# A change to a kernel

A Trainium2 kernel in Tile. Each change is traced through the code before it is run; then its result is given, and at the end why.

## The inputs

From the reference program:

~~~python
D_MODEL = 1024
BATCH = 1
SEQ = 2048
DEPTH = 1
GRID_W = 64
HEAD_DIM = 64
NA_HEADS = D_MODEL // 256
NA_WIDTH = NA_HEADS * HEAD_DIM
NA_KR_MAX = 8
NA_KC = 16
MLA_HEADS = D_MODEL // 128
MLA_NOPE = 64
MLA_ROPE = 32
MLA_V = 64
MLA_Q_RANK = 384
MLA_KV_RANK = 256
MLA_WIDTH = MLA_HEADS * MLA_V
ROPE_THETA = 10000.0
Q_BLOCK = 128
CONV_WIDTH = D_MODEL // 4
CONV_K = 3
D_MIX = NA_WIDTH + MLA_WIDTH + CONV_WIDTH
D_IN = 3 * NA_WIDTH + MLA_Q_RANK + MLA_KV_RANK + MLA_ROPE + 3 * CONV_WIDTH
OUT_GROUPS = D_MIX // HEAD_DIM
D_FF = -(-8 * D_MODEL // (3 * 256)) * 256
EPS = 1e-6
kernel_name = 'hybrid_na_mla_shortconv_encoder'
_drawn_inputs = setup_inputs
def setup_inputs(seed: int = 0) -> dict:
    key = jax.random.key(seed)
    ks = jax.random.split(key, 24)
    f32 = jnp.float32
    def dense(k, shape, fan_in, mult=1.0):
        return jax.random.normal(k, shape, f32) * (mult * fan_in ** -0.5)
    def gain(k, shape):
        return 1.0 + 0.05 * jax.random.normal(k, shape, f32)
    def small(k, shape, s):
        return s * jax.random.normal(k, shape, f32)
    L = DEPTH
    return {
        'x': jax.random.normal(ks[0], (BATCH, SEQ, D_MODEL), f32),
        'c': jax.random.normal(ks[1], (BATCH, D_MODEL), f32),
        'positions': jnp.broadcast_to(jnp.arange(SEQ, dtype=jnp.int32), (BATCH, SEQ)),
        'norm1_g': gain(ks[2], (L, D_MODEL)),
        'norm2_g': gain(ks[3], (L, D_MODEL)),
        'w_ada': dense(ks[4], (L, D_MODEL, 6 * D_MODEL), D_MODEL, 0.5),
        'b_ada': small(ks[5], (L, 6 * D_MODEL), 0.02),
        'w_in': dense(ks[6], (L, D_MODEL, D_IN), D_MODEL),
        'na_q_g': gain(ks[7], (L, HEAD_DIM)),
        'na_k_g': gain(ks[8], (L, HEAD_DIM)),
        'na_rpb': small(ks[9], (L, NA_HEADS, 2 * NA_KR_MAX - 1, 2 * NA_KC - 1), 0.05),
        'mla_q_a_g': gain(ks[10], (L, MLA_Q_RANK)),
        'mla_kv_a_g': gain(ks[11], (L, MLA_KV_RANK)),
        'mla_w_uq': dense(ks[12], (L, MLA_Q_RANK, MLA_HEADS * (MLA_NOPE + MLA_ROPE)), MLA_Q_RANK),
        'mla_w_ukv': dense(ks[13], (L, MLA_KV_RANK, MLA_HEADS * (MLA_NOPE + MLA_V)), MLA_KV_RANK),
        'mla_qn_g': gain(ks[14], (L, MLA_NOPE)),
        'mla_kn_g': gain(ks[15], (L, MLA_NOPE)),
        'mla_qr_g': gain(ks[16], (L, MLA_ROPE)),
        'mla_kr_g': gain(ks[17], (L, MLA_ROPE)),
        'conv_w': dense(ks[18], (L, CONV_K, CONV_WIDTH), CONV_K),
        'conv_b': small(ks[19], (L, CONV_WIDTH), 0.02),
        'out_norm_g': gain(ks[20], (L, D_MIX)),
        'w_out': dense(ks[21], (L, D_MIX, D_MODEL), D_MIX),
        'w_gu': dense(ks[22], (L, D_MODEL, 2 * D_FF), D_MODEL),
        'w_down': dense(ks[23], (L, D_FF, D_MODEL), D_FF),
    }
def setup_inputs(seed=0):
    import zlib
    import numpy as np
    out = dict(_drawn_inputs(seed))
    spreads = {}
    factors = {'norm1_g': 3.715,
     'norm2_g': 4.034,
     'na_q_g': 8.0,
     'na_k_g': 8.0,
     'na_rpb': 8.0,
     'mla_q_a_g': 8.0,
     'mla_kv_a_g': 5.076,
     'mla_qn_g': 8.0,
     'mla_kn_g': 8.0,
     'mla_qr_g': 8.0,
     'mla_kr_g': 8.0,
     'conv_b': 64.0,
     'out_norm_g': 4.079}
    for name, (base, spread) in spreads.items():
        noise = np.random.default_rng([zlib.crc32(name.encode()), seed]).standard_normal(out[name].shape)
        drawn = base * np.exp(spread * noise) if base else spread * noise
        out[name] = __import__('jax').numpy.asarray(drawn.astype(out[name].dtype))
    for name, factor in factors.items():
        out[name] = (out[name] * factor).astype(out[name].dtype)
    return out
~~~

## The kernel

This version passes the check below. Parts that the changes do not touch are left out, as marked.

~~~python
import math
from collections import deque
from contextlib import ExitStack
from functools import partial
import numpy as np
import concourse.bass as bass
import concourse.tile as tile
from concourse import mybir
from concourse.masks import make_identity
from concourse._compat import with_exitstack
F32 = mybir.dt.float32
F32R = mybir.dt.float32r
# ... lines 13 to 18 left out
PSUM = bass.MemoryType.PSUM
DRAM = bass.MemoryType.DRAM
P = 128
T = 2048
D = 1024
KD = D // P
CH = 512
NCH = T // CH
NTT = CH // P
HD = 64
NAH = 4
MH = 8
NOPE = 64
ROPE = 32
QKD = NOPE + ROPE
QR = 384
KVR = 256
FF = 2816
NFF = FF // P
EPS = 1e-6
GW = 64
# ... lines 40 to 55 left out
RWIN = [(0, 11), (4, 15), (12, 15), (20, 12)]
# ... lines 57 to 68 left out
def encoder_trunk(ctx: ExitStack, tc: tile.TileContext, x, cols, pos, inv, rg, ind, sel, b_ada, w_ada, w_adat, crow, w_in, w_conv3,
# ... lines 70 to 72 left out
    dma = nc.sync.dma_start
    const = ctx.enter_context(tc.tile_pool(name="const", bufs=1))
    dram = ctx.enter_context(tc.tile_pool(name="dram", bufs=1, space=DRAM))
    def scratch(shape, name):
        return dram.tile(shape, F32, name=name)
# ... lines 78 to 88 left out
    ident = const.tile([P, P], F32, name="ident")
# ... lines 90 to 100 left out
    a2 = const.tile([P, KD], F32, name="a2")
    b2 = const.tile([P, KD], F32, name="b2")
    g1b = const.tile([P, D], F32, name="g1b")
    g2b = const.tile([P, D], F32, name="g2b")
# ... lines 105 to 111 left out
    with ExitStack() as c1:
        mk = lambda name, bufs, **kw: c1.enter_context(tc.tile_pool(name=name, bufs=bufs, reuse_waits="tile", **kw))
# ... lines 114 to 123 left out
        wh = mk("wh", 3)
        lat = mk("lat", 2)
        ev = mk("ev", 2)
# ... lines 127 to 131 left out
            return banks["tp"].tile([P, CH], F32, name="tp")
# ... lines 133 to 172 left out
            def put():
                ps = bank_tp()
                pe.matmul(ps, ones_f, st["acc"], start=True, stop=True)
                v.tensor_tensor(out=dst[:, js], in0=dst[:, js], in1=ps, op=ALU.add)
            return [partial(load, k0) for k0 in range(0, KD, 2)] + [lambda: None, lambda: None, put]
        NT = T // P
# ... lines 179 to 220 left out
        def split_w(raw, kk, n, eng=v):
            hi = wh.tile([P, 2, CH], F32R, name="whi")
            lo = wh.tile([P, 2, CH], F32R, name="wlo")
# ... lines 224 to 227 left out
        raws = []
        def load_raw(parts):
            raw = wr.tile([P, 2, CH], F32, name="raw")
# ... lines 231 to 234 left out
        stream, loaded, split, taken = [], [], [], [0]
# ... lines 236 to 243 left out
        def weights_next():
            i = taken[0]
            taken[0] += 1
            load_upto(i + 5)
            split_upto(i + 3)
            return split[i]
        side, slow, rare, ticks = deque(), deque(), deque(), [0]
# ... lines 251 to 261 left out
        def tok_major(ps, hT, nk, n, k, hi, lo):
# ... lines 263 to 266 left out
            for t in range(NTT):
                sl = slice(t * P, (t + 1) * P)
# ... lines 269 to 275 left out
        def steps(nk):
            ks = [0] + list(range(nk % 2 or 2, nk + 1, 2))
            return [(a, b - a) for a, b in zip(ks, ks[1:])]
        def proj(hT, nk, n, before=None):
            ps = [bank_mm() for _ in range(NTT)]
            for k0, kk in steps(nk):
                hi, lo = weights_next()
# ... lines 283 to 293 left out
        def split_scaled(tp, hi, lo, gcol, w=P):
# ... lines 295 to 298 left out
        def load_x(c, t, xt):
            xx = xp.tile([P, D], F32, name="xx")
# ... lines 301 to 315 left out
        def modulate(tp, hT, f, eng, scalar=False):
            th = hp.tile([P, CH], F32R, name="hh")
            tl = hp.tile([P, CH], F32R, name="hl")
            s.activation(th, tp, AF.Identity, scale=a1[:, f:f + 1], bias=b1[:, f:f + 1])
            hf = junkp.tile([P, CH], F32, name="hf", bufs=2)
# ... lines 321 to 326 left out
        def p_cq(c, ps, then=None):
            cq = tm.tile([P, NTT, QR], F32, name="cq")
            ss = small.tile([P, NTT], F32, name="ssq")
# ... lines 330 to 335 left out
            rs = small.tile([P, NTT], F32, name="rsq")
# ... lines 337 to 340 left out
        def t_cq(c, cq, cqT):
            def flip(k):
                tp = transposes(lambda t: cq[:, t, k * P:(k + 1) * P], P)
                th = latq.tile([P, CH], F32R, name="cqh")
# ... lines 345 to 349 left out
        def p_ckv(c, hT):
            ps = proj(hT, KD, NKV)
            ckv = tm.tile([P, NTT, NKV], F32, name="ckv")
            ss = small.tile([P, 2 * NTT], F32, name="ssk")
            for t in range(NTT):
# ... lines 355 to 357 left out
                s.activation(junk[:, KVR:NKV], ckv[:, t, KVR:], AF.Square,
                             accum_out=ss[:, NTT + t:NTT + t + 1])
            rs = small.tile([P, 2 * NTT], F32, name="rsk")
# ... lines 361 to 374 left out
        def t_ckv(c, a, ckvT):
            ckv, kr = a
            csl = slice(c * CH, (c + 1) * CH)
            def flip(k):
                tp = transposes(lambda t: ckv[:, t, k * P:(k + 1) * P], P)
                th = lat.tile([P, CH], F32R, name="ckh")
# ... lines 381 to 392 left out
        def heads_norm(ps):
            qk = tm.tile([P, NTT, CH], F32, name="qk")
            ss = small.tile([P, NTT, 8], F32, name="ssn")
# ... lines 396 to 400 left out
            rs = small.tile([P, NTT, 8], F32, name="rsn")
# ... lines 402 to 409 left out
        def t_nqk(c, qk):
            csl = slice(c * CH, (c + 1) * CH)
# ... lines 412 to 419 left out
                    tg = junkp.tile([P, CH], F32, name="hf", bufs=2)
# ... lines 421 to 428 left out
        def p_nv(c, hT):
            csl = slice(c * CH, (c + 1) * CH)
# ... lines 431 to 438 left out
        def feat_major(ps, hT, k, hi, lo):
            first, last = k == 0, k == KD - 1
            th, tl = hT[k]
            for i in range(3):
                sl = slice(i * P, (i + 1) * P)
# ... lines 444 to 446 left out
        def p_conv(c, hT, j):
            ps = [bank_mm() for _ in range(3)]
            for k0 in range(0, KD, 2):
                hi, lo = weights_next()
# ... lines 451 to 455 left out
            gc = junkp.tile([P, CH], F32, name="hf", bufs=2)
            s.activation(gc, ps[2], AF.Copy)
            return gc
        def conv(c, j, ps, gc=None):
            tok0 = c * CH
            ut = cv.tile([P, CH + 4], F32, name="ut")
            gb = cv.tile([P, CH + 2], F32, name="gb")
# ... lines 463 to 488 left out
        def p_uq(c, cqT, grp):
            ps = proj(cqT, QR // P, QR)
            ss = small.tile([P, 2, NTT * 4], F32, name="ssu")
# ... lines 492 to 504 left out
            rs = small.tile([P, 2, NTT * 4], F32, name="rsu")
# ... lines 506 to 521 left out
        def t_uq(c, a, grp):
            qn, qrr = a
            csl = slice(c * CH, (c + 1) * CH)
# ... lines 525 to 544 left out
        def t_kn(c, kn):
            csl = slice(c * CH, (c + 1) * CH)
# ... lines 547 to 566 left out
        for k0 in range(0, KD, 2):
# ... lines 568 to 586 left out
        with ExitStack() as c0:
            for name, n in (("tp", 1), ("mm", 7)):
                banks[name] = c0.enter_context(tc.tile_pool(name=name + "0", bufs=n, reuse_waits="tile", space=PSUM))
# ... lines 590 to 632 left out
        banks.update(tp=mk("ptp", 2, space=PSUM), mm=mk("pmm", 6, space=PSUM))
# ... lines 634 to 645 left out
        with tc.manual_schedule(engines={ET.PE, ET.SP}):
            for c in range(NCH):
# ... lines 648 to 655 left out
                if not lastc:
                    xn, hn = [], []
# ... lines 658 to 692 left out
    c4 = ctx.enter_context(ExitStack())
    mk4 = lambda name, bufs, **kw: c4.enter_context(tc.tile_pool(name=name, bufs=bufs, reuse_waits="tile", **kw))
    with ExitStack() as c3:
        mk3 = lambda name, bufs, **kw: c3.enter_context(tc.tile_pool(name=name, bufs=bufs, reuse_waits="tile", **kw))
# ... lines 697 to 699 left out
        def load_head(h):
# ... lines 701 to 703 left out
            kh = hd.tile([QKD + 1, T], F32R, name="kh")
            kl = hd.tile([QKD, T], F32R, name="kl")
            vt = hd.tile([P, T // P, HD], F32, name="vt")
            ns, rs = slice(h * NOPE, (h + 1) * NOPE), slice(h * ROPE, (h + 1) * ROPE)
# ... lines 708 to 718 left out
        def max_step(h, qc, j, mx):
            qh, _, kh = heads[h][:3]
            t, i = j // 2, j % 2
            qs = qh[:QKD, qc * CH + t * P:qc * CH + (t + 1) * P]
            ps = pmx.tile([P, 2, CH], F32, name="ps")
# ... lines 724 to 731 left out
        with ExitStack() as c2:
            mk = lambda name, bufs, **kw: c2.enter_context(tc.tile_pool(name=name, bufs=bufs, reuse_waits="tile", **kw))
# ... lines 734 to 743 left out
            bias, nqs, vts, ots = {}, {}, {}, {}
# ... lines 745 to 747 left out
            def load_keys(i, c):
                csl = slice(c * CH, (c + 1) * CH)
                for e in range(2):
                    dma(nks[i][e * HD:(e + 1) * HD, :, csl].bitcast(F32), heads_of((nkhd, nkld)[i], c * CH, CH))
            def load_unit(r, cg):
                r0, nr = RWIN[r]
# ... lines 754 to 759 left out
                rows = nvt.rearrange("(r q) d -> q r d", q=GW)[c0:c0 + wc]
# ... lines 761 to 771 left out
            def scores(r, cg, h):
                r0, nr = RWIN[r]
# ... lines 774 to 777 left out
                for i in range(2):
                    kw = nks[i][:, h].rearrange("p (r q) -> p r q", q=GW)[:, r0:r0 + nr, c0:c0 + wc]
# ... lines 780 to 793 left out
            def flip(r, cg, h, pr):
                kt = kts(r, cg)
                tp = pst.tile([P, CH], F32, name="tp")
                for j, (o, n) in enumerate(kt):
                    pe.transpose(out=tp[:n, j * P:(j + 1) * P], in_=pr[:, o:o + n], identity=ident)
                pt = nw.tile([P, 4, P], F32, name="pt", bufs=4)
                n0 = kt[0][1]
                nf = sum(1 for _, n in kt if n == n0)
                s.activation(pt[:n0, :nf], tp[:n0, :nf * P].rearrange("p (j q) -> p j q", q=P), AF.Copy)
                if nf < len(kt):
                    n = kt[-1][1]
                    s.activation(pt[:n, nf], tp[:n, nf * P:(nf + 1) * P], AF.Copy)
                return pt
            def values(r, cg, hp, pair):
                kt = kts(r, cg)
                op = pso.tile([P, CH], F32, name="op")
                for j, (o, n) in enumerate(kt):
                    for e, pt in enumerate(pair):
                        h = 2 * hp + e
                        pe.matmul(op[e * HD:(e + 1) * HD, :P], vts[(r, cg)][:n, j, h * HD:(h + 1) * HD], pt[:n, j],
                                  start=j == 0, stop=j == len(kt) - 1, skip_group_check=True)
                if cg == 0:
                    ots[hp] = nop.tile([P, CH], F32, name=f"ot{hp}")
                s.activation(ots[hp].rearrange("p (r q) -> p r q", q=GW)[:, :, cg * 16:(cg + 1) * 16],
                             op[:, :P].rearrange("p (r q) -> p r q", q=16), AF.Copy)
                if cg == 3:
                    dma(mixT[hp * P:(hp + 1) * P, r * CH:(r + 1) * CH], ots[hp])
            units = [(r, cg, h) for r in range(4) for cg in range(4) for h in range(NAH)]
            prs, pts = {}, {}
            S1, S2 = 3, 5
            M0 = len(units) - 22
            NKA = (len(raws) - 18, len(raws) - 4)
            with tc.manual_schedule(engines={ET.SP}):
                with tc.high_priority():
                    for c in range(NCH):
                        with tc.issue_after(raws[NKA[0] + c].ins):
                            load_keys(0, c)
                    with tc.issue_after(raws[NKA[1]].ins):
                        load_bias((0, 0))
                    for c in range(2):
                        with tc.issue_after(raws[NKA[1] + c].ins):
# ... lines 835 to 838 left out
                for i in range(len(units) + S2):
# ... lines 840 to 842 left out
                            mxs[u] = new_max()
                        max_step(*u, j, mxs[u])
                    if i < len(units):
                        r, cg, h = units[i]
                        with tc.issue_after(last_store[0].ins):
                            if h == 1 and 12 <= i + 4 < len(units):
                                load_unit(*units[i + 4][:2])
                            if (r, h) == (0, 0) and 1 <= cg < 3:
                                load_keys(1, cg + 1)
                            if (r, cg, h) == (2, 0, 0):
                                load_head(0)
                        prs[i] = scores(*units[i])
                    if 0 <= i - S1 < len(units):
                        pts[i - S1] = flip(*units[i - S1], prs.pop(i - S1))
                    w = i - S2
                    if 0 <= w < len(units) and w % 2:
                        r, cg, h = units[w]
                        values(r, cg, h // 2, (pts.pop(w - 1), pts.pop(w)))
                hds.append(mk3("hdb", 1, side="right"))
# ... lines 862 to 872 stand in the diff
        mo = mk("mo", 1)
        pmi = mk("pmi", 1, space=PSUM)
        pso = mk("pso", 1, space=PSUM)
        pst = mk("pst", 2, space=PSUM)
        def tmp(dt=F32):
            return t2.tile([P, CH], dt, name="t2")
        indf = sqp.tile([P, KD * 16], F32, name="indf")
        selr = sqp.tile([48, KD * P], F32R, name="selr")
        rhl = sqp.tile([48, CH], F32R, name="rhl")
        v.memset(rhl.bitcast(F32), 0.0)
        dma(indf, ind)
        for hf in range(2):
            it = tmp()
            dma(it[:48], sel[:, hf * CH:(hf + 1) * CH])
            v.tensor_copy(selr[:, hf * CH:(hf + 1) * CH], it[:48])
        def dw_load(w, gb, row0, n, half, k0):
            hs = slice(half * CH, (half + 1) * CH)
            kk = min(2, n - k0)
            raw = dwr.tile([P, 2, CH], F32, name="draw")
            dma(raw[:, :kk], w[row0 + k0 * P:row0 + (k0 + kk) * P, hs].rearrange("(k p) n -> p k n", p=P))
            g.tensor_tensor(out=raw[:, :kk], in0=raw[:, :kk], in1=gb[:, None, hs].broadcast_to([P, kk, CH]),
                            op=ALU.mult)
# ... lines 895 to 902 stand in the diff
            lat = xnp.tile([P, NTT, CH], F32, name="xn")
            halves = lambda ap: ap.rearrange("(f p) n -> p f n", p=P)
            def load(f0):
                f1 = f0 + 2
                dma(mh_[:, f0:f1].bitcast(F32), halves(mixT[f0 * P:f1 * P, csl]))
                if 2 <= f0 < 6:
                    dma(lat[:, f0 - 2:f1 - 2], halves(mixU[(f0 - 2) * P:(f1 - 2) * P, csl]))
            load(0)
            load(6)
            st = bank()
            raws, sqs = {}, []
            order = (0, 1, 6, 7, 2, 3, 4, 5)
            def stats():
                for e in range(4):
                    f, sq = sqs.pop(0)
                    pe.matmul(st[e * 32:e * 32 + 16], indf[:, f * 16:(f + 1) * 16], sq, start=f in order[:4],
                              stop=f in order[4:], skip_group_check=True)
            for i, f in enumerate(order):
                raw = mh_[:, f].bitcast(F32)
                if 2 <= f < 6:
                    adders[f % 2].tensor_tensor(out=lat[:, f - 2], in0=raw, in1=lat[:, f - 2], op=ALU.add)
                    raw = lat[:, f - 2]
                raws[f] = raw
                sq = tmp()
                if c > 1:
                    g.tensor_tensor(out=sq, in0=raw, in1=raw, op=ALU.mult)
                else:
                    s.activation(sq, raw, AF.Square)
                sqs.append((f, sq))
                if i in (1, 3):
                    load(order[i + 3])
                if i % per == per - 1:
                    yield
                if i == 5:
                    stats()
            yield
            stats()
            yield
            v2 = tmp()
            for o in range(0, P, 32):
                v.scalar_tensor_tensor(v2[:16], st[o:o + 16], 1.0 / HD, v2[:16] if o else e2, ALU.mult, ALU.add)
            s.activation(e2, v2[:16], AF.Ln)
            r2 = tmp()
            s.activation(r2[:16], e2, AF.Exp, scale=-0.5)
            yield
            w2 = tmp()
            v.tensor_tensor(out=w2[:16], in0=r2[:16], in1=r2[:16], op=ALU.mult)
            v.scalar_tensor_tensor(w2[:16], w2[:16], -0.5, v2[:16], ALU.mult, ALU.mult)
            v.scalar_tensor_tensor(e2, w2[:16], 1.5, r2[:16], ALU.add, ALU.mult)
            s.activation(rhl[:16], e2, AF.Copy)
            v.tensor_tensor(out=rhl[32:], in0=e2, in1=rhl[:16].bitcast(F32), op=ALU.subtract)
            yield
            yield
            for f in range(KD):
                if f % bper == 0:
                    yield
                ps = bank()
                pe.matmul(ps, selr[:, f * P:(f + 1) * P], rhl, start=True, stop=True)
                vv = tmp()
                v.scalar_tensor_tensor(vv, raws[f], colt[:, C_ON + f:C_ON + f + 1], ps, ALU.mult, ALU.mult)
                s.activation(mh_[:, f], vv, AF.Copy)
                adders[f % 2].tensor_tensor(out=ml_[:, f], in0=vv, in1=mh_[:, f].bitcast(F32), op=ALU.subtract)
            res.extend((mh_[:, f], ml_[:, f]) for f in range(KD))
        NP = T // P // 2
        def gather_max(u):
            m4 = mxp.tile([P, NTT], F32, name="m4")
            v.reduce_max(m4, mxs.pop(u), axis=AX.X)
            return m4
        def put_max(u, m4):
# ... lines 972 to 974 left out
            pe.transpose(out=tp[:NTT, :P], in_=m4, identity=ident)
# ... lines 976 to 991 left out
        def sums(u, tl, stage):
# ... lines 993 to 1002 left out
            elif stage == 1:
                tl["ah"] = mo.tile([P, CH], F32R, name="ah")
                s.activation(tl["ah"], acc[:, 0], AF.Copy)
            elif stage == 2:
                tl["al"] = mo.tile([P, CH], F32R, name="al")
                g.tensor_tensor(out=tl["al"], in0=acc[:, 0], in1=tl["ah"].bitcast(F32), op=ALU.subtract)
# ... lines 1009 to 1012 left out
            else:
                s2 = ms.tile([1, CH], F32, name="s2")
                s.activation(s2, tl["sp"][:1], AF.Square, scale=math.sqrt(EPS))
                dma(s2d[h:h + 1, qc * CH:(qc + 1) * CH], s2)
        def score(u, kp):
            h, qc = u
            qh, ql, kh, kl, _ = heads[h]
            qsl = slice(qc * CH, (qc + 1) * CH)
            st = pst.tile([P, 2, CH], F32, name="st")
            for e in range(2):
                ks = slice((2 * kp + e) * P, (2 * kp + e + 1) * P)
                pe.matmul(st[:, e], kh[:, ks], qh[:, qsl], start=True, stop=False)
                pe.matmul(st[:, e], kh[:QKD, ks], ql[:, qsl], start=False, stop=False)
                pe.matmul(st[:, e], kl[:, ks], qh[:QKD, qsl], start=False, stop=True)
            return st
        def weights(u, kp, st, tl):
            p = pw.tile([P, 2, CH], F32, name="p32")
            s.activation(p, st, AF.Exp, scale=SC)
            tl["p"][kp] = p
        def add_sums(kp, tl):
            acc, p = tl["acc"], tl["p"]
            if kp:
                a = p[0] if kp == 1 else acc
                g.tensor_tensor(out=acc[:, 0], in0=a[:, 0], in1=p[kp][:, 0], op=ALU.add)
                v.tensor_tensor(out=acc[:, 1], in0=a[:, 1], in1=p[kp][:, 1], op=ALU.add)
# ... lines 1038 to 1042 left out
        with tc.manual_schedule(engines={ET.PE, ET.Activation, ET.DVE, ET.Pool}):
            for n in range(0, nslots + 6, 2):
# ... lines 1045 to 1065 left out
                if tail and u:
                    next(side, None)
# ... lines 1068 to 1073 left out
                    pv(pu, pk + 1, ptl)
                    if pk == NP - 2:
                        finish(pu, ptl)
                if u:
                    if nxt:
                        max_step(*nxt, kp + 1, mxs[nxt])
                    add_sums(kp, tl)
                    weights(u, kp + 1, score(u, kp + 1), tl)
                    if kp == 0 and ui + 1 < len(mla) and mla[ui + 1] in mxs:
                        m4 = gather_max(mla[ui + 1])
                    if kp == 2 and m4 is not None:
                        put_max(mla[ui + 1], m4)
                        m4 = None
                if prev:
                    for stage, at in enumerate((0, 2, 2, 4, 4)):
                        if kp == at:
                            sums(prev, state[prev], stage)
                            if stage == 4:
                                del state[prev]
                if ui == len(mla) - 3 and kp == NP - 2:
# ... lines 1094 to 1100 stand in the diff
                if ui == len(mla) - 1 and kp == 2 and u:
# ... lines 1102 to 1292 stand in the diff
def _bias_tables(rpb):
    rows = T // GW
    outs = []
    for rc in range(3):
        rgi = (0, 1, 3)[rc]
        for cc in range(3):
            cgi = (0, 1, 3)[cc]
            r0, nr = RWIN[rgi]
            c0, wc = CWIN[cgi]
            rq = np.arange(8)[:, None, None, None] + 8 * rgi
            cq = np.arange(16)[None, :, None, None] + 16 * cgi
            rk = np.arange(nr)[None, None, :, None] + r0
            ck = np.arange(wc)[None, None, None, :] + c0
            rs = np.clip(rq - 4, 0, rows - 8)
            cs = np.clip(cq - 8, 0, GW - 16)
            ok = (rk >= rs) & (rk < rs + 8) & (ck >= cs) & (ck < cs + 16)
            dr = np.clip(rk - rq + 7, 0, 14)
            dc = np.clip(ck - cq + 15, 0, 30)
            ok, dr, dc = np.broadcast_arrays(ok, dr, dc)
            t = np.where(ok[None], rpb[:, dr, dc], np.float32(NEG)).astype(rpb.dtype)
            outs.append(t.reshape(rpb.shape[0], 128, nr * wc).transpose(1, 0, 2).reshape(128, -1))
    return np.ascontiguousarray(np.concatenate(outs, axis=1))
# ... lines 1315 to 1320 left out
def _layout(i):
    z = {k: np.asarray(a) for k, a in i.items()}
    dup = lambda a: np.concatenate([a, a])
    rows = np.concatenate([
# ... lines 1325 to 1328 left out
    return {
        "x": z["x"][0],
        "cols": np.ascontiguousarray(rows.T),
        "pos": np.ascontiguousarray(z["positions"][0].reshape(T // P, P).T),
# ... lines 1333 to 1338 left out
        "w_adat": np.ascontiguousarray(np.concatenate([z["w_ada"][0][:, :2 * D], z["w_ada"][0][:, 3 * D:5 * D]], axis=1).T),
        "crow": z["c"],
        "w_in": z["w_in"][0][:, :1440],
        "w_conv3": z["w_in"][0][:, 1440:].reshape(D, 3, 2, P).transpose(0, 2, 1, 3).reshape(D, 6 * P),
# ... lines 1343 to 1345 left out
        "w_out": z["w_out"][0],
        "w_gu": z["w_gu"][0],
        "w_down": z["w_down"][0],
    }
def kernel(**inputs):
# ... lines 1351 to 1353 left out
    arrays, args = {}, []
    for name, a in _layout(inputs).items():
        a = np.ascontiguousarray(a)
        arrays[f"in_{name}"] = a
        args.append(nc.dram_tensor(f"in_{name}", a.shape, mybir.dt.from_np(a.dtype), kind="ExternalInput").ap())
    o = nc.dram_tensor("out_0", (T, D), F32, kind="ExternalOutput").ap()
    with tile.TileContext(nc, schedule_with_timeline_sim=True) as tc:
        encoder_trunk(tc, *args, o)
    r = run_bass_kernel_spmd(nc, [arrays], core_ids=[0])
    return r.results[0]["out_0"].reshape(1, T, D)
~~~

## The check

Each version is built for the chip and then run in the instruction-level simulator with its race detector on. The run must end, and the outputs must be finite and agree with the reference within bounds. A version can fail by a data race, a semaphore race, a deadlock, NaN or inf, wrong values, a read of memory that it has not written, or a refusal by the build. The simulator fills memory that was never written with NaN and refuses most reads of bytes that still belong to an earlier tile. Tile gives a tile its slot at its first write; tiles of one tag take their slots in the order in which the code first writes them, while other ready work may be reordered; a deadlock over slots is found when the kernel is built. The race detector takes semaphore waits and drains, with what follows from them, as order. Queue order serves between TensorE's matmuls and transposes, except in the row-tile case below; on another engine it does not order a compute instruction's write after an earlier compute instruction's read, whatever the distance. It also counts as data races, when nothing orders them, two engines on one PSUM bank and 32-partition quadrant, reads included; two matmuls from different row tiles of one tiling mode into one bank and quadrant; and two Pool instructions in which different Q7 cores both read or both write the same 16 partitions, the cores being counted from each operand's start partition. A wait on an engine's compute instruction covers its earlier compute instructions. Most reads of SBUF or PSUM bytes last written under another tensor's name are refused, padding included.

## Change 1, to the kernel above

~~~diff
--- before.py
+++ after.py
@@ -862,11 +862,12 @@
                 load_head(1)
         mk = mk3
         tTa = mk4("tTa", 1)
-        sqp = mk4("sqp", 1)
         small = mk4("small3", 4)
         t2 = mk4("t2", 6)
-        xnp = mk4("xnp", 2)
-        dwr = mk4("dwr", 3)
+        dwr = mk4("dwr", 4)
+        c5 = ctx.enter_context(ExitStack())
+        sqp = c5.enter_context(tc.tile_pool(name="sqp", bufs=1, reuse_waits="tile"))
+        xnp = c5.enter_context(tc.tile_pool(name="xnp", bufs=1, reuse_waits="tile"))
         pw = mk("pw", 6)
         acp = mk("acp", 2)
         ms = mk("ms", 1)
@@ -895,8 +896,7 @@
             return raw, kk
         def mix_in(c, pool, bank, res, adders, per, bper):
             csl = slice(c * CH, (c + 1) * CH)
-            mh_ = pool.tile([P, KD, CH], F32R, name="th")
-            ml_ = pool.tile([P, KD, CH], F32R, name="tl")
+            mh_, ml_ = pool("th"), pool("tl")
             e2 = sqp.tile([16, CH], F32, name="e2")
             g.memset(e2, EPS)
             dma(e2[4:12], s2d[:, csl])
@@ -1094,7 +1094,7 @@
                     mT = []
                     spare = pmx.tile([P, 2, CH], F32, name="ps")
                     nbank = iter(range(2 * KD))
-                    side = mix_in(0, tTa, lambda: spare[:, next(nbank) % 2], mT, (v, g), 2, 1)
+                    side = mix_in(0, lambda n: tTa.tile([P, KD, CH], F32R, name=n), lambda: spare[:, next(nbank) % 2], mT, (v, g), 2, 1)
                     next(side)
                 if tail and u:
                     next(side, None)
@@ -1102,191 +1102,309 @@
                     pre = [dw_load(w_out, g1b, 0, KD, 0, k0) for k0 in (0, 2)]
             for _ in side:
                 pass
-    mk = mk4
-    x1p = [mk("x1a", 1, side="right")]
-    wsp = mk("wsp", 3, side="right")
-    tTb = mk("tTb", 1)
-    sgp = mk("sgp", 2)
-    actp = mk("actp", 4)
-    x1p.append(mk("x1b", 1))
-    pgu = mk("pgu", 4, space=PSUM)
-    pacc = mk("pacc", 4, space=PSUM)
-    bank = lambda: pgu.tile([P, CH], F32, name="gu")
-    def dw_prep(raw, kk):
-        hi = wsp.tile([P, 2, CH], F32R, name="whi")
-        lo = wsp.tile([P, 2, CH], F32R, name="wlo")
-        s.activation(hi[:, :kk], raw[:, :kk], AF.Copy)
-        v.tensor_tensor(out=lo[:, :kk], in0=raw[:, :kk], in1=hi[:, :kk].bitcast(F32), op=ALU.subtract)
-        return hi, lo
-    def gate_load(ff, u):
-        raw = dwr.tile([P, KD, P], F32, name="draw")
-        dma(raw, w_gu[:, u * FF + ff * P:u * FF + (ff + 1) * P].rearrange("(k p) n -> p k n", p=P))
-        return (raw,)
-    def gate_prep(raw):
-        hi = wsp.tile([P, KD, P], F32R, name="whi")
-        lo = wsp.tile([P, KD, P], F32R, name="wlo")
-        s.activation(hi, raw, AF.Copy)
-        v.tensor_tensor(out=lo, in0=raw, in1=hi.bitcast(F32), op=ALU.subtract)
-        return hi, lo
-    GS = 4
-    groups = [(f0, min(GS, NFF - f0)) for f0 in range(0, NFF, GS)]
-    stream, loaded, split = [], list(pre), []
-    def rows_of(w, gb, row0, n):
+    PAIRS = NCH // 2
+    KH = KD // 2
+    mq = lambda name, bufs, **kw: c4.enter_context(tc.tile_pool(name=name, bufs=bufs, reuse_waits="tile", side="right", **kw))
+    blk = mq("blk", 1)
+    wsp = mq("wsp", 6)
+    bankp = mk4("bank", 8, space=PSUM)
+    bank = lambda: bankp.tile([P, CH], F32, name="bk")
+    x1d = scratch([T, D], "x1d")
+    h2d = scratch([D, T], "h2d")
+    actd = scratch([FF, T], "actd")
+    def split2(src, n=2):
+        out = []
+        for e in range(n):
+            w = wsp.tile([P, 2, CH], F32R, name="whl")
+            s.activation(w[:, 0], src[:, e], AF.Copy)
+            v.tensor_tensor(out=w[:, 1], in0=src[:, e], in1=w[:, 0].bitcast(F32), op=ALU.subtract)
+            out.append(w)
+        return out
+    stream, loaded, units, done = [], list(pre), [], []
+    def item(raws, load, prep, n):
+        stream.append((raws, load, prep))
+        units.extend((len(stream) - 1, e) for e in range(n))
+    def unit_split(raw, e):
+        raw, kk = raw
+        w = wsp.tile([P, 2, CH], F32R, name="whl")
+        s.activation(w[:, 0], raw[:, e], AF.Copy)
+        v.tensor_tensor(out=w[:, 1], in0=raw[:, e], in1=w[:, 0].bitcast(F32), op=ALU.subtract)
+        return w
+    def rows_of(w, gb, row0, n, half):
+        for k0 in range(0, n, 2):
+            item(1, partial(dw_load, w, gb, row0, n, half, k0), unit_split, min(2, n - k0))
+    ORDER = ("B11", "T2", "B21", "T3", "T1", "T4", "B22")
+    def gate_load(f, u):
+        raws = []
+        for kh in range(2):
+            raw = dwr.tile([P, KH, 2 * P], F32, name="draw")
+            dma(raw, w_gu[kh * KH * P:(kh + 1) * KH * P, u * FF + f * P:u * FF + (f + 2) * P].rearrange("(k p) n -> p k n", p=P))
+            raws.append(raw)
+        return {"raw": raws}
+    def gate_prep(st, e):
+        r0, r1 = st["raw"]
+        blocks = {"B11": r0[:, :, :P], "B12": r0[:, :, P:], "B21": r1[:, :, :P], "B22": r1[:, :, P:]}
+        name = ORDER[e]
+        def comb(out, a, b, op):
+            t = t2.tile([P, KH, P], F32, name="t2")
+            g.tensor_tensor(out=t, in0=a, in1=b, op=op)
+            st[out] = t
+        if name == "T2":
+            comb("T1", blocks["B12"], blocks["B11"], ALU.subtract)
+            comb("T2", blocks["B22"], st["T1"], ALU.subtract)
+        elif name == "T3":
+            comb("T3", blocks["B22"], blocks["B12"], ALU.subtract)
+        elif name == "T4":
+            comb("T4", blocks["B21"], st["T2"], ALU.subtract)
+        src = blocks.get(name)
+        if src is None:
+            src = st[name]
+        w = wsp.tile([P, 2, KH, P], F32R, name="whl")
+        s.activation(w[:, 0], src, AF.Copy)
+        v.tensor_tensor(out=w[:, 1], in0=src, in1=w[:, 0].bitcast(F32), op=ALU.subtract)
+        return w
+    def act_load(ff, c):
+        raw = dwr.tile([P, 2, CH], F32, name="draw")
+        dma(raw, actd[ff * P:(ff + 2) * P, c * CH:(c + 1) * CH].rearrange("(k p) n -> p k n", p=P))
+        return raw, 2
+    for c in range(NCH):
         for half in range(2):
-            for k0 in range(0, n, 2):
-                stream.append((dw_load, dw_prep, (w, gb, row0, n, half, k0)))
-    def early(c):
-        return 1 <= c < NCH - 1
-    for c in range(2):
-        rows_of(w_out, g1b, 0, KD)
-    for c in range(NCH):
-        for f0, n in groups:
-            if f0 + n == NFF and early(c):
-                rows_of(w_out, g1b, 0, KD)
-            for f in range(f0, f0 + n):
-                for u in range(2):
-                    stream.append((gate_load, gate_prep, (f, u)))
-            rows_of(w_down, g2b, f0 * P, n)
+            rows_of(w_out, g1b, 0, KD, half)
+    for p in range(PAIRS):
+        for f in range(0, NFF, 2):
+            for u in range(2):
+                item(2, partial(gate_load, f, u), gate_prep, 7)
+        for c in (2 * p, 2 * p + 1):
+            for half in range(2):
+                for ff in range(0, NFF, 2):
+                    item(1, partial(dw_load, w_down, g2b, ff * P, 2, half, 0), unit_split, 0)
+                    item(1, partial(act_load, ff, c), unit_split, 0)
+                    i = len(stream)
+                    units.extend((i - 2 + k, e) for e in range(2) for k in range(2))
     taken = [0]
-    def weights_next():
+    AHEAD = 3
+    def unit_next():
         i = taken[0]
         taken[0] += 1
-        while len(loaded) < min(i + 5, len(stream)):
-            ld, _, args = stream[len(loaded)]
-            loaded.append(ld(*args))
-        while len(split) < min(i + 3, len(stream)):
-            j = len(split)
-            split.append(stream[j][1](*loaded[j]))
-        return split[i]
+        li = units[i][0]
+        room = AHEAD
+        j = li + 1
+        while j < len(stream) and room >= stream[j][0]:
+            room -= stream[j][0]
+            j += 1
+        while len(loaded) < min(j, len(stream)):
+            loaded.append(stream[len(loaded)][1]())
+        while len(done) < min(i + 4, len(units)):
+            k, e = units[len(done)]
+            if k >= len(loaded):
+                break
+            done.append(stream[k][2](loaded[k], e))
+        return done[i]
     def step(side, n=1):
         for _ in range(n):
-            next(side, None)
-    def accumulate(lhs, x1, side, n_side=1, done=None):
-        n = len(lhs)
-        blocks = [(half, k0) for half in range(2) for k0 in range(0, n, 2)]
-        for i, (half, k0) in enumerate(blocks):
+            for gen in side:
+                next(gen, None)
+    def three(ps, th, tl, wh, wl, first, last):
+        pe.matmul(ps, th, wh, start=first, stop=False, skip_group_check=True)
+        pe.matmul(ps, th, wl, start=False, stop=False, skip_group_check=True)
+        pe.matmul(ps, tl, wh, start=False, stop=last, skip_group_check=True)
+    def out_proj(c, lhs, side):
+        for half in range(2):
             hs = slice(half * CH, (half + 1) * CH)
-            if k0 == 0:
-                ps = [pacc.tile([P, CH], F32, name="pa") for _ in range(NTT)]
-            hi, lo = weights_next()
-            if callable(x1) and i > 1:
-                x1 = x1()
-            for k in range(k0, min(k0 + 2, n)):
+            ps = [bank() for _ in range(NTT)]
+            xs = []
+            for k in range(KD):
+                w = unit_next()
+                if k == 2:
+                    for t in range(NTT):
+                        xx = tmp()
+                        dma(xx, x[c * CH + t * P:c * CH + (t + 1) * P, hs])
+                        xs.append(xx)
                 th, tl = lhs[k]
-                first, last = k == 0, k == n - 1
                 for t in range(NTT):
                     sl = slice(t * P, (t + 1) * P)
-                    pe.matmul(ps[t], th[:, sl], hi[:, k - k0], start=first, stop=False)
-                    pe.matmul(ps[t], th[:, sl], lo[:, k - k0], start=False, stop=False)
-                    pe.matmul(ps[t], tl[:, sl], hi[:, k - k0], start=False, stop=last)
-                step(side, n_side)
-            if k0 + 2 >= n:
-                for t in range(NTT):
-                    v.tensor_tensor(out=x1[t][:, hs], in0=x1[t][:, hs], in1=ps[t], op=ALU.add)
-                if done:
-                    done(half)
-        return x1
-    def load_x1(c):
-        x1 = []
+                    three(ps[t], th[:, sl], tl[:, sl], w[:, 0], w[:, 1], k == 0, k == KD - 1)
+                step(side)
+            for t in range(NTT):
+                v.tensor_tensor(out=xs[t], in0=xs[t], in1=ps[t], op=ALU.add)
+            for t in range(NTT):
+                dma(x1d[c * CH + t * P:c * CH + (t + 1) * P, hs], xs[t])
+        for gen in side:
+            for _ in gen:
+                pass
+    def norm2(c, name):
+        yield
+        yield
+        x1 = blk.tile([P, NTT, D], F32, name=name)
         for t in range(NTT):
-            xx = x1p[c % 2].tile([P, D], F32, name=f"x1_{t}")
-            dma(xx, x[c * CH + t * P:c * CH + (t + 1) * P, :])
-            x1.append(xx)
-        return x1
-    def norm2(x1, res):
+            dma(x1[:, t], x1d[c * CH + t * P:c * CH + (t + 1) * P, :])
+        yield
         ss = small.tile([P, NTT, 2], F32, name="ss3")
         for hf in range(2):
             for t in range(NTT):
-                s.activation(tmp(), x1[t][:, hf * CH:(hf + 1) * CH], AF.Square, accum_out=ss[:, t, hf:hf + 1])
+                s.activation(tmp(), x1[:, t, hf * CH:(hf + 1) * CH], AF.Square, accum_out=ss[:, t, hf:hf + 1])
         s1 = small.tile([P, NTT], F32, name="s13")
         v.reduce_sum(s1, ss, axis=AX.X)
         rs = small.tile([P, NTT], F32, name="rs3")
         rstd(rs, s1, NTT, 1.0 / D)
-        hh = tTa.tile([P, KD, CH], F32R, name="th")
-        hl = tTa.tile([P, KD, CH], F32R, name="tl")
-        xns = []
-        for hf in range(2):
-            xn = xnp.tile([P, NTT, CH], F32, name="xn")
-            for t in range(NTT):
-                v.tensor_scalar(xn[:, t], x1[t][:, hf * CH:(hf + 1) * CH], rs[:, t:t + 1], None, ALU.mult)
-            xns.append(xn)
+        for t in range(NTT):
+            v.tensor_scalar(x1[:, t], x1[:, t], rs[:, t:t + 1], None, ALU.mult)
         yield
         yield
         yield
-        for hf in range(2):
-            for f in range(4):
-                yield
-                tp = bank()
+        hs = []
+        for f in range(KD):
+            yield
+            tp = bank()
+            for t in range(NTT):
+                pe.transpose(out=tp[:, t * P:(t + 1) * P], in_=x1[:, t, f * P:(f + 1) * P], identity=ident)
+            h = tmp()
+            s.activation(h, tp, AF.Identity, scale=a2[:, f:f + 1], bias=b2[:, f:f + 1])
+            hs.append(h)
+            if f % 2:
+                for e in range(2):
+                    dma(h2d[(f - 1 + e) * P:(f + e) * P, c * CH:(c + 1) * CH], hs[f - 1 + e])
+    PLACE = {"A11": "th", "S2": "tl", "A12": "q0", "S3": "q1", "S1": "q2", "A22": "m0", "S4": "m1"}
+    spare = [t2]
+    def block_load(p, i, j, k):
+        a = spare[0].tile([P, CH], F32, name="t2" if spare[0] is t2 else "ev")
+        f, c = j * KH + k, 2 * p + i
+        dma(a, h2d[f * P:(f + 1) * P, c * CH:(c + 1) * CH])
+        return a
+    def put(S, op, k, src):
+        if op not in S:
+            pool = tTa if PLACE[op] in ("th", "tl") else blk
+            S[op] = pool.tile([P, 2, KH, CH], F32R, name=PLACE[op])
+        s.activation(S[op][:, 0, k], src, AF.Copy)
+        v.tensor_tensor(out=S[op][:, 1, k], in0=src, in1=S[op][:, 0, k].bitcast(F32), op=ALU.subtract)
+    def operands_early(p, S):
+        for k in range(KH):
+            a11, a12 = block_load(p, 0, 0, k), block_load(p, 0, 1, k)
+            a21, a22 = block_load(p, 1, 0, k), block_load(p, 1, 1, k)
+            put(S, "A11", k, a11)
+            put(S, "A12", k, a12)
+            g.tensor_tensor(out=a22, in0=a21, in1=a22, op=ALU.add)
+            put(S, "S1", k, a22)
+            s2 = spare[0].tile([P, CH], F32, name="t2" if p == 0 else "ev")
+            g.tensor_tensor(out=s2, in0=a22, in1=a11, op=ALU.subtract)
+            put(S, "S2", k, s2)
+            g.tensor_tensor(out=a21, in0=a11, in1=a21, op=ALU.subtract)
+            put(S, "S3", k, a21)
+            yield
+    def operands_late(p, S):
+        for k in range(KH):
+            a22, a12 = block_load(p, 1, 1, k), block_load(p, 0, 1, k)
+            put(S, "A22", k, a22)
+            for e in range(2):
+                g.tensor_tensor(out=a12, in0=a12, in1=S["S2"][:, e, k].bitcast(F32), op=ALU.subtract)
+            put(S, "S4", k, a12)
+    def gate_set(S, after):
+        def prod(ps, op, first):
+            w = unit_next()
+            for k in range(KH):
+                ks = slice(k * P, (k + 1) * P)
+                th, tl = S[op][:, 0, k], S[op][:, 1, k]
+                pe.matmul(ps, w[:, 0, k], th, start=first and k == 0, stop=False, skip_group_check=True)
+                pe.matmul(ps, w[:, 0, k], tl, start=False, stop=False, skip_group_check=True)
+                pe.matmul(ps, w[:, 1, k], th, start=False, stop=k == KH - 1, skip_group_check=True)
+        a = bank()
+        prod(a, "A11", True)
+        p1 = ev.tile([P, CH], F32, name="ev")
+        s.activation(p1, a, AF.Copy)
+        b = bank()
+        prod(b, "S2", True)
+        u2 = ev.tile([P, CH], F32, name="ev")
+        v.tensor_tensor(out=u2, in0=p1, in1=b, op=ALU.add)
+        prod(a, "A12", False)
+        after(0, 0, a)
+        prod(b, "S3", False)
+        u3 = ev.tile([P, CH], F32, name="ev")
+        v.tensor_tensor(out=u3, in0=p1, in1=b, op=ALU.add)
+        c = bank()
+        prod(c, "S1", True)
+        v.tensor_tensor(out=u3, in0=u3, in1=c, op=ALU.add)
+        after(1, 1, u3)
+        prod(b, "A22", False)
+        v.tensor_tensor(out=p1, in0=p1, in1=b, op=ALU.add)
+        after(1, 0, p1)
+        prod(c, "S4", False)
+        v.tensor_tensor(out=u2, in0=u2, in1=c, op=ALU.add)
+        after(0, 1, u2)
+    def gate_up(p, f, S):
+        gates, outs = {}, {}
+        def gate(i, j, t):
+            if (i, j) == (0, 0):
+                gates[i, j] = ev.tile([P, CH], F32, name="ev")
+            else:
+                gates[i, j] = t
+            s.activation(gates[i, j], t, AF.Silu)
+        def up(i, j, t):
+            sg = gates[i, j]
+            (v if (i, j) == (0, 0) else g).tensor_tensor(out=sg, in0=sg, in1=t, op=ALU.mult)
+            outs[i, j] = sg
+        gate_set(S, gate)
+        stores()
+        gate_set(S, up)
+        for (i, j), t in outs.items():
+            rows, csl = slice((f + j) * P, (f + j + 1) * P), slice((2 * p + i) * CH, (2 * p + i + 1) * CH)
+            pending.append((actd[rows, csl], t))
+    pending = []
+    def stores():
+        while pending:
+            dma(*pending.pop(0))
+    def down(c, half, side, n_side=1):
+        hs = slice(half * CH, (half + 1) * CH)
+        ps = [bank() for _ in range(NTT)]
+        xs = []
+        for f0 in range(0, NFF, 2):
+            for e in range(2):
+                w, a = unit_next(), unit_next()
                 for t in range(NTT):
-                    pe.transpose(out=tp[:, t * P:(t + 1) * P], in_=xns[hf][:, t, f * P:(f + 1) * P], identity=ident)
-                ff = hf * 4 + f
-                s.activation(hh[:, ff], tp, AF.Identity, scale=a2[:, ff:ff + 1], bias=b2[:, ff:ff + 1])
-                h32 = tmp()
-                v.tensor_scalar(h32, tp, a2[:, ff:ff + 1], b2[:, ff:ff + 1], ALU.mult, ALU.add)
-                (g if f % 2 else v).tensor_tensor(out=hl[:, ff], in0=h32, in1=hh[:, ff].bitcast(F32), op=ALU.subtract)
-        res.extend((hh[:, f], hl[:, f]) for f in range(KD))
-    def gate_up(h2, side):
-        for u in range(2):
-            hi, lo = weights_next()
-            ps = bank()
-            for k in range(KD):
-                th, tl = h2[k]
-                pe.matmul(ps, hi[:, k], th, start=k == 0, stop=False)
-                pe.matmul(ps, hi[:, k], tl, start=False, stop=False)
-                pe.matmul(ps, lo[:, k], th, start=False, stop=k == KD - 1)
-            if u == 0:
-                sg = sgp.tile([P, CH], F32, name="sg")
-                s.activation(sg, ps, AF.Silu)
-            else:
-                v.tensor_tensor(out=sg, in0=sg, in1=ps, op=ALU.mult)
-            step(side)
-        ah = actp.tile([P, CH], F32R, name="ah")
-        al = actp.tile([P, CH], F32R, name="al")
-        s.activation(ah, sg, AF.Copy)
-        g.tensor_tensor(out=al, in0=sg, in1=ah.bitcast(F32), op=ALU.subtract)
-        return ah, al
-    none = iter(())
+                    sl = slice(t * P, (t + 1) * P)
+                    three(ps[t], a[:, 0, sl], a[:, 1, sl], w[:, 0], w[:, 1], f0 + e == 0, f0 + e == NFF - 1)
+                step(side, n_side)
+            if f0 == 0:
+                stores()
+            if f0 == NFF - 6:
+                for t in range(NTT):
+                    xx = ev.tile([P, CH], F32, name="ev")
+                    dma(xx, x1d[c * CH + t * P:c * CH + (t + 1) * P, hs])
+                    xs.append(xx)
+        for t in range(NTT):
+            v.tensor_tensor(out=xs[t], in0=xs[t], in1=ps[t], op=ALU.add)
+            pending.append((out[c * CH + t * P:c * CH + (t + 1) * P, hs], xs[t]))
     with tc.manual_schedule(engines={ET.PE, ET.SP}):
-        x1s, mTs, h2s = {}, {0: mT}, {c: [] for c in range(NCH)}
+        mTs = {0: mT}
         def mix(c):
             mTs[c] = []
-            return mix_in(c, tTb, bank, mTs[c], (v, g), 2, 2)
-        def out_proj(c, side, n_side):
-            x1s[c] = accumulate(mTs[c], lambda: load_x1(c), side, n_side)
-            for _ in side:
-                pass
-        out_proj(0, mix(1), 1)
-        out_proj(1, norm2(x1s[0], h2s[0]), 1)
-        def store(c, half):
-            hs = slice(half * CH, (half + 1) * CH)
-            for t in range(NTT):
-                dma(out[c * CH + t * P:c * CH + (t + 1) * P, hs], x1s[c][t][:, hs])
-        for c in range(NCH):
-            x1 = x1s[c]
-            side = none
-            for f0, n in groups:
-                final = f0 + n >= NFF
-                if f0 == GS and c:
-                    for t in range(NTT):
-                        dma(out[(c - 1) * CH + t * P:(c - 1) * CH + (t + 1) * P, :], x1s[c - 1][t])
-                if f0 == GS and 2 <= c + 2 - (c > 0) < NCH:
-                    side = mix(c + 2 - (c > 0))
-                if final and early(c):
-                    for _ in side:
-                        pass
-                    out_proj(c + 1, none, 0)
-                nside = norm2(x1s[c + 1], h2s[c + 1]) if final and c + 1 < NCH else none
-                if final:
-                    for _ in side:
-                        pass
-                    step(nside)
-                acts = [gate_up(h2s[c], nside if final else side) for _ in range(n)]
-                if final:
-                    step(nside, 2)
-                accumulate(acts, x1, nside, 2,
-                           lambda half: store(c, half) if final and c == NCH - 1 else None)
-                for _ in nside:
-                    pass
+            alloc = lambda n: (tTa if c % 2 == 0 else blk).tile([P, KD, CH], F32R, name=(n if c % 2 == 0 else "m" + "hl".index(n[1]).__str__()))
+            return mix_in(c, alloc, bank, mTs[c], (v, g), 2, 2)
+        S = {}
+        out_proj(0, mTs[0], [mix(1)])
+        out_proj(1, mTs[1], [mix(2), norm2(0, "q0")])
+        out_proj(2, mTs[2], [mix(3), norm2(1, "q1")])
+        out_proj(3, mTs[3], [operands_early(0, S)])
+        c5.close()
+        ev = mk4("ev", 12)
+        spare[0] = ev
+        for p in range(PAIRS):
+            operands_late(p, S)
+            for f in range(0, NFF, 2):
+                gate_up(p, f, S)
+            last = p == PAIRS - 1
+            if not last:
+                S = {}
+                side = [norm2(2 * p + 2, "m0"), norm2(2 * p + 3, "m1")]
+                down(2 * p, 0, side[:1])
+                down(2 * p, 1, side[1:])
+                side = [operands_early(p + 1, S)]
+                down(2 * p + 1, 0, side)
+                down(2 * p + 1, 1, [])
+            else:
+                for c in (2 * p, 2 * p + 1):
+                    for half in range(2):
+                        down(c, half, [])
+        stores()
     if dbg:
         for name, ap in dbg.items():
             dma(ap, {"mixT": mixT, "s2d": s2d}[name])
~~~

### Trace

1. Hunks in order.
 - Pools: `dwr` 3 to 4 slots, `xnp` 2 to 1; `sqp` and `xnp` move into a closable stack `c5`; `t2 = mk4("t2", 6)` is unchanged.
 - `mix_in`: takes a callable for its two tiles `th`/`tl`.
 - `side = mix_in(0, lambda n: ...)`: the same tiles for chunk 0.
 - Tail: `x1a/x1b/tTb/sgp/actp/pgu/pacc` are replaced by `blk` (tags q0,q1,q2,m0,m1), `wsp` 6, `bank` 8 PSUM banks, later `ev` 12, and DRAM `x1d`, `h2d`, `actd`. The gate/up product becomes a seven-product block scheme; out projection and down projection are rewritten. SP and PE run under `tc.manual_schedule(engines={ET.PE, ET.SP})`.

2. SBUF space.
 - Old tail: tTa 32, sqp 8.5, t2 12, xnp 16, dwr 12, x1 32, wsp 24, tTb 32, sgp 4, actp 16 = 188.5 KiB.
 - New tail before `c5.close()`: tTa 32, t2 12, dwr 16, c5 16.5, blk 5 x 16 = 80, wsp 6 x 4 = 24, total 180.5. After it: 164 + ev 24 = 188.
 - The peak does not grow. `c5` sits above `dwr` on the left and `blk`/`wsp` are on the right, so closing `c5` and opening `ev` keeps stack order. PSUM is 8 banks, as 4 + 4 was. Space closes.

3. Is the seven-product algebra right?
 - `ORDER` is B11, T2, B21, T3, T1, T4, B22; `gate_set` consumes A11, S2, A12, S3, S1, A22, S4, which matches pairwise.
 - With T1=B12-B11, T2=B22-T1, T3=B22-B12, T4=B21-T2 and S1=A21+A22, S2=S1-A11, S3=A11-A21, S4=A12-S2: C11 = A11·B11 + A12·B21 is in `a`; C22 = P1+S2T2+S3T3+S1T1; C21 = P1+S2T2+S3T3+A22·T4; C12 = P1+S2T2+S1T1+S4·B22. All four are right.
 - Restarting `a`, `b`, `c` with `start=False` after a read keeps adding, since by the PSUM page of the Trainium skill only TensorE instructions change the bits and a matmul without `first_mm` does not clear them, and each tile owns its bank. The algebra closes.

4. Mix tiles. For odd c the name is `"m" + str("hl".index(n[1]))`, giving m0 and m1; for even c, th and tl in `tTa`. `mix(2)` rewrites th/tl after `out_proj(0)`; `mix(3)` rewrites m0/m1 after `out_proj(1)`. The readers precede the writers in program order, so this closes.

5. Tag `t2`, six slots, now also carries `xx` in `out_proj`. Does `out_proj(0)` with `mix(1)` jam?
 - Steps at k=0 and k=1 leave sq0..3 live. At k=2 four `xx` DMAs follow: xx0 and xx1 take the last slots, and xx2 waits on SP for sq0.
 - sq0 is read by the first `stats()`, reached in the step after k=3. Its weights: `unit_next` at k=2 has already loaded items up to li+3, so k=3 needs no later SP transfer. PE reaches `stats()`, sq0..3 free, xx2, xx3, sq4 and sq5 get slots.
 - sq6 then waits for the sq4 matmul of the second `stats()` at k=5; that is PE work with its own weights loaded ahead. It moves.
 - `w2` at k=7 finds xx x 4, v2 and r2 in place and waits for an `xx` store. Those stores need only `ps` and DVE adds, not `w2`, and no SP transfer in front of them needs `w2`; DVE is not manual. It moves.

6. `out_proj(1)` and `out_proj(2)` add `norm2`.
 - Its junk squares take a `t2` slot each and drop it at once. h0 waits behind `w2`, but its bank is only one of eight.
 - In half 1 the order is h2, xx x 4, vv0, vv1, h3: five held, one rolling, and in the code the h2 and h3 stores on SP stand after h3. h4 with h5 and xx x 4 makes exactly six. These pass, narrowly.

7. `out_proj(3, mTs[3], [operands_early(0, S)])`. `spare[0]` is still `t2`, since `ev` is opened after this call, so `block_load` uses `spare[0].tile([P, CH], F32, name="t2" ...)`: the same tag and six slots.
 - Steps at k=0 and k=1: a11, a12, a21, a22, s2, five slots, all released by ACT, DVE and Pool readers.
 - At k=2, before the step, `xx = tmp()` and `dma(xx, x[...])` run four times. Four slots are held until `dma(x1d[...], xs[t])` after k=7, because that store is the last reader.
 - The step at k=2 then emits, on SP, loads of a11, a12, a21, a22 in that order. Two slots are left, so a11 and a12 take them.

8. Can a11, a12 or a21 leave before a22 arrives?
 - a12 is read only by `put(S, "A12", k, a12)`, so it frees and a21 takes its slot.
 - a11 is read by `g.tensor_tensor(out=s2, in0=a22, in1=a11, ...)`, which needs a22. It stays.
 - a21 is read by `g.tensor_tensor(out=a22, in0=a21, in1=a22, op=ALU.add)`, which needs a22. It stays.
 - Count: xx x 4 + a11 + a21 = 6. a22 needs a seventh.

9. Can an `xx` slot free instead? Its releasing reader is the store to `x1d`, a `nc.sync` DMA emitted after all eight k of this half. SP is a manual engine, kept in program order, and the a22 load stands in front of that store. So the a22 load waits for a slot that only a later transfer of the same queue can free. PE and DVE may finish k=7 and the adds, but that does not release `xx`. The cycle closes: a22 load, then `xx` release, then the `x1d` store, then SP past the a22 load.
 - Would another first-write order avoid it? Tiles of a tag are first written in code order, and `xx` comes before a11 in the code. No.

10. Remaining places.
 - After `c5.close()`, `operands_early(1, S)` uses `ev` with 12 slots and no `xx` from `t2`. In `down`, four `ev` tiles for `xs` are taken only at `f0 == NFF - 6`, after the early side steps.
 - `x1d` is written in `out_proj(c)` before `norm2(c)` loads it; `h2d` for chunks 0 and 1 is written by the end of `out_proj(2)`; `actd` stores go out through `stores()` between the two gate sets of the next pair or in `down` at `f0 == 0`, the last pair before the later weights that read it. No earlier fault is found here.

11. Weighing. Values, space and DRAM order hold as far as printed. The slot shortage in `out_proj(3)` depends only on the code order of `t2` and of SP, so it holds on every schedule: seven live tiles against six slots, with the release behind the waiter. Forecast: the build finds a deadlock over tag `t2`.

Verdict before the run: it deadlocks (chance of passing: 5 in 100).

### Result

The version deadlocked.

~~~text
DeadlockException: Deadlock detected!
Tile t2_15135 (needed by I-15136, InstDMACopy from kernel.py::1272) is waiting for a slot of tag 't2' (without tag= or offset=, a tile's tag is its name) of pool 't2' (bufs=6); all of that tag's slots are held by t2_15109, t2_15111, t2_15113, t2_15115, t2_15129, t2_15133.
If the tiles on a line above must be live at the same time, raise bufs= for their tag or give some of them another tag.
  line 1478, in kernel: with tile.TileContext(nc, schedule_with_timeline_sim=True) as tc:
~~~

## Trying a fix

Step 9 found it: t2_15136 would be the seventh; t2_15135 is the a22 load, I-15136; t2_15109 to t2_15115 are likely the four `xx`, t2_15129 and t2_15133 a11 and a21. A repair must keep `xx` out of `operands_early(0, S)`; taking it after that side's four steps costs no space.

~~~diff
--- before.py
+++ after.py
@@ -1216,5 +1216,5 @@
             for k in range(KD):
                 w = unit_next()
-                if k == 2:
+                if k == (KH if c == NCH - 1 else 2):
                     for t in range(NTT):
                         xx = tmp()
~~~

In `out_proj(3)` all twenty side tiles are written in steps k=0 to 3, at most five live together, before `xx` at k=4; the second half has no side left. There, four `xx` plus T1 and T2 make exactly six, and T3 comes after the stores. Chunks 0 to 2 and all space totals stay. The run had not reached the `ev` tail: its recount peaks at eleven of twelve slots, but values and left-out lines remain a risk. Chance of passing: 77 in 100.

The patched version passed the check.

The run confirms that `xx` after the side's fourth step frees chunk 3; the build, values and `ev` tail pass, though the version was not run on a chip. It cures the fault, giving up earlier `xx` loads in both halves, though only the first needs it. "A repair must keep `xx` out" is too strict: the message also offers more slots or another tag, and with eight slots the four `xx`, a11, a21, a22 and s2 would fit together. "t2_15136 would be the seventh" is false: t2_15135 waits. "At most five live together" and `ev` "peaks at eleven" omit the next k's tiles, which can fill six and twelve slots.

## Why change 1 failed

A tile's slot comes free only after its last use. On a manually scheduled queue, a load waiting for a slot must therefore not stand ahead of the transfer without which no slot can come free; the kernel's `manual_schedule` with `ET.SP` sets that order. Before the change the residual rows lived in the `x1a`/`x1b` pools, outside `t2`, and no block operands were loaded through that tag.

On a chip. The build stops while the instructions are being ordered, so no program exists and nothing reaches a chip.

The trace in hindsight. Steps 7 to 9 decided it, and they hold, down to a12 having left. Recounted: step 2's 188.5, 180.5 and 188 KiB hold, as does step 3's algebra.

Steps 5 and 6 forecast that `out_proj(0)` to `out_proj(2)` get through on six slots. The patched version leaves those calls and the tag's six slots as they were, so its pass bears that forecast out. It also keeps the block scheme, the DRAM scratch order and the `ev` pool that steps 3 and 10 closed.

To carry over. When a change makes long-held tiles and other loads share one tag, count the tiles that must be live together at the worst point and check whether the transfer that releases a slot sits behind the waiting load on a manually scheduled queue.
